# A change to a kernel

A Trainium2 kernel in raw Bass. Each change is traced through the code before it is run; then its result is given, and at the end why.

## The inputs

From the reference program:

~~~python
D_MODEL = 1024
BATCH = 1
SEQ = 512
DEPTH = 2
DEC_BATCH = 1
DEC_SEQ = 512
PAST_LEN = 128
N_META = 16
N_MIXERS = 2
N_ATTN_LAYERS = (DEPTH + 1) // 2
N_SSD_LAYERS = DEPTH // 2
EPS = 1e-6
MLA_HEADS = 16
QK_NOPE_DIM = 64
QK_ROPE_DIM = 32
QK_HEAD_DIM = QK_NOPE_DIM + QK_ROPE_DIM
V_HEAD_DIM = 64
Q_LORA_RANK = 384
KV_LORA_RANK = 256
ROPE_BASE = 10000.0
Q_BLOCK = 128
D_INNER = 2 * D_MODEL
SSD_HEAD_DIM = 64
SSD_HEADS = D_INNER // SSD_HEAD_DIM
SSD_GROUPS = 4
HEADS_PER_GROUP = SSD_HEADS // SSD_GROUPS
D_STATE = 128
D_CONV = 5
CONV_DIM = D_INNER + 2 * SSD_GROUPS * D_STATE
CHUNK = 128
META_PAD = CHUNK - N_META
FFN_HIDDEN = -(-8 * D_MODEL // (3 * 256)) * 256
kernel_name = 'hybrid_mla_ssd_encoder'
~~~

The reference program's inputs, by name, type and shape:

~~~text
x_prompt: float32 [1, 512, 1024]
x_sample: float32 [1, 512, 1024]
meta_tokens: float32 [16, 1024]
mix_norm: float32 [2, 1024]
ffn_norm: float32 [2, 1024]
mla_w_in: float32 [1, 1024, 672]
mla_q_norm: float32 [1, 384]
mla_kv_norm: float32 [1, 256]
mla_w_q_up: float32 [1, 384, 1536]
mla_w_kv_up: float32 [1, 256, 2048]
mla_q_head_norm: float32 [1, 96]
mla_k_head_norm: float32 [1, 96]
mla_w_out: float32 [1, 1024, 1024]
ssd_w_in: float32 [1, 1024, 5184]
ssd_conv_w: float32 [1, 5, 3072]
ssd_conv_b: float32 [1, 3072]
ssd_dt_bias: float32 [1, 2, 32]
ssd_a_log: float32 [1, 2, 32]
ssd_d: float32 [1, 32]
ssd_norm: float32 [1, 2048]
ssd_w_out: float32 [1, 2048, 1024]
ffn_w_gate: float32 [2, 1024, 2816]
ffn_w_up: float32 [2, 1024, 2816]
ffn_w_down: float32 [2, 2816, 1024]
final_norm: float32 [1024]
~~~

## The kernel

This version passes the check below. Parts that the changes do not touch are left out, as marked.

~~~python
import math
from contextlib import ExitStack, contextmanager
import numpy as np
import concourse.bass as bass
from concourse import mybir
F32 = mybir.dt.float32
F32R = mybir.dt.float32r
I32 = mybir.dt.int32
ALU = mybir.AluOpType
ACT = mybir.ActivationFunctionType
AX_X = mybir.AxisListType.X
AX_XY = mybir.AxisListType.XY
# ... lines 13 to 17 left out
L = N_META + SEQ
T = NSEQ * L
# ... lines 20 to 25 left out
KD = D_MODEL // P
EPS = 1e-6
HEADS, NOPE, ROPE, VD = 16, 64, 32, 64
QK = NOPE + ROPE
PAIRS = HEADS // 2
Q_RANK, KV_RANK = 384, 256
KQ, KKV = Q_RANK // P, KV_RANK // P
# ... lines 33 to 40 left out
F_STEPS = F_TILES // F_STEP
# ... lines 42 to 46 left out
HALF = 4
GC = HPG * SP_
SCAN = GROUPS * WIN
JOBS = 7
READS = 7
# ... lines 52 to 57 stand in the diff
FACTOR_BANKS = (2, 5)
SOON = 4
TURN_BANKS = (4, 6, 7, 4)
LAST_TURN_BANKS = (0, 1, 3, 4)
CW = 106
KB = 5
KW = NSEQ * KB
QHALF = L // 2
PER_HEAD = NSEQ * KB
A_SCORE, A_TURN, A_OUT, A_PREP, A_STAT = 0, 2, 4, 5, 7
TURN_DVE = 3
RING = 4
# ... lines 70 to 72 left out
U_MLA_IN = KQ + KKV + 1
# ... lines 74 to 80 left out
U0_OUT = U0_PAIR + PAIRS * U_PAIR
# ... lines 82 to 94 left out
KH = KD // 2
PRODUCT_PAIRS = 2 * (F_STEPS - 1)
# ... lines 97 to 101 left out
LAST_PAIR = PRODUCT_PAIRS - 1
def product_order():
    order = []
    for p in range(LAST_PAIR):
# ... lines 106 to 109 left out
    p = LAST_PAIR
# ... lines 111 to 116 left out
UP_TAKEN = {0: 1, 3: 2, 1: 3, 2: 4}
LAST_UP_TAKEN = {3: 1, 0: 2, 1: 3, 2: 4}
PRODUCTS = 7 * PRODUCT_PAIRS
DOWN_ORDER = (1, 5, 6, 3, 7, 2, 4)
DOWN_GROUPS = (F_STEPS - 1) // 2
# ... lines 122 to 127 stand in the diff
    return (base, base + 4) if p % 2 == 0 else (base + 3, base + 5)
def step_down(u0, i):
    return u0 + PLAIN + 6 * i + 1 if i < F_STEPS - 1 else u0 + PLAIN + 6 * i
# ... lines 131 to 137 stand in the diff
    def __init__(self, k, u0, v0):
        self.first, self.u0, self.v0, self.down = k == 0, u0, v0, v0 + PLAIN - 2
        self.w = L if self.first else SEQ
        self.n = NSEQ * self.w
        self.gain = ("ffn0", "ffn1")[k]
        self.parts = 2 if self.first else 1
        self.products = product_order()
        if not self.first:
            self.products += [(PRODUCT_PAIRS + sp, k) for sp in range(DOWN_PAIRS) for k in DOWN_ORDER]
        self.at = {x: t for t, x in enumerate(self.products)}
        self.ready = {5: 1, 7: 2, 6: 3, 4: 4} if self.first else {6: 1, 5: 2, 7: 3, 4: 4}
    def taken(self, p, q):
        if self.first or p % 2 == 0:
            return 4 * p + (LAST_TAKEN if p == LAST_PAIR else TAKEN)[q]
        return 4 * p + (LAST_UP_TAKEN if p == LAST_PAIR else UP_TAKEN)[q]
    def cut(self, ap):
        return ap.rearrange("p (h n) -> p h n", h=self.parts)
# ... lines 155 to 164 left out
for _name, _w in (("mix0", KD), ("ffn0", KD), ("mix1", KD), ("ffn1", KD), ("final", KD),
                  ("q_norm", KQ), ("kv_norm", KKV), ("q_head", 2), ("k_nope", 1), ("k_rope", 1),
# ... lines 167 to 180 left out
class Counts:
# ... lines 182 to 189 left out
    def want(self, sem, k=1):
        self.seen[sem.name] = self.seen.get(sem.name, 0) + k
        return self._value(0, sem)
    def ahead(self, sem, k=1):
        return self._value(0, sem) + k
    def adds(self, sem, k=1):
        self.made[sem.name] = self.made.get(sem.name, 0) + k
        return k
    def given(self, sem):
        assert self.made.get(sem.name, 0) > 0
# ... lines 200 to 223 left out
def prep_orders():
# ... lines 225 to 228 left out
    for j in range(HEADS - 1):
# ... lines 230 to 237 left out
            prep += [("v", nxt // 4, i) for i in range(len(V_PARTS))]
        if nxt % 2 and nxt + 1 < HEADS:
            prep += [("k", (nxt + 1) // 2, s) for s in both]
            stats.append(("k", (nxt + 1) // 2))
# ... lines 242 to 247 stand in the diff
def window_start(w):
    return w // CPS * L + N_META + w % CPS * CK if w < WIN else (w - WIN) * L
def real(ap):
    return seqs(ap)[:, :, N_META:]
def encoder(nc, tensors):
# ... lines 253 to 263 left out
    opd_d = nc.dram_tensor("opd", (OPERANDS, DOWN_GROUPS, P, F_STEP * SEQ), F32, kind="Internal").ap()
    keys_d = nc.dram_tensor("keyf", (PAIRS, 2 * KW, CW), F32, kind="Internal").ap()
# ... lines 266 to 269 left out
    H = sb("H", [P, KD, T])
# ... lines 271 to 280 left out
    MX, SSUM, SINV = (sb(n, [CW, RING]) for n in ("MX", "SSUM", "SINV"))
# ... lines 282 to 300 left out
    with ExitStack() as s:
        Chi, Clo = sb("Chi", [P, KQ + KKV, T], F32R, s), sb("Clo", [P, KQ + KKV, T], F32R, s)
# ... lines 303 to 306 left out
        with ExitStack() as s2:
            QR = sb("QR", [P, T], F32, s2)
            PR = [sb(f"PR{k}", [CW, L], F32, s2) for k in range(2)]
# ... lines 310 to 313 left out
    with ExitStack() as s:
        Ohi, Olo = sb("Ohi", [P, KD, T], F32R, s), sb("Olo", [P, KD, T], F32R, s)
    with ExitStack() as s:
# ... lines 317 to 323 left out
        with ExitStack() as s2:
            TFS.append([sb(f"TF{k}r", [P, 2, KH, SEQ], F32, s2) for k in range(1, 4)])
            SUMS = [[sb(n, [P, KH * P], F32, s2) for n in ("S1r", "S4r", "O6")]]
# ... lines 327 to 383 left out
        f.sg, f.hq = ([f.quarter(t, q) for q in range(4)] for t in ((GATE, SILU), (HID, SQ)))
# ... lines 385 to 445 left out
    PS = base.enter_context(nc.psum_tensor("PS", [P, 8, 512], F32))
# ... lines 447 to 479 left out
    hi_ready, u_ready = sem("hi_ready"), sem("u_ready")
# ... lines 481 to 484 left out
    prep_full, prep_taken, stats_full, stats_taken = (sem(n) for n in ("prep_full", "prep_taken", "stats_full", "stats_taken"))
# ... lines 486 to 489 left out
    sc_full, nb_ready, p_full, pt_full = (sem(n) for n in ("sc_full", "nb_ready", "p_full", "pt_full"))
    pt_vector, pt_scalar, rinv_ready = sem("pt_vector"), sem("pt_scalar"), sem("rinv_ready")
    ov_full, o_evicted, w_high = sem("ov_full"), sem("o_evicted"), sem("w_high")
    o_split = sem("o_split")
# ... lines 494 to 522 left out
    def _(sp):
# ... lines 524 to 629 left out
        def save_quadrant(f, p, q):
            sp.wait_ge(f.quad_taken.sem, f.quad_taken.at(f.taken(p, q)))
            tiles = hid_d[F_STEP * (p // 2 + 1):F_STEP * (p // 2 + 2)]
            sp.dma_start(f.quarter(tiles, q), f.hq[q]).then_inc(f.quad_out[q].sem, 16)
        def load_down(f, n):
# ... lines 635 to 638 left out
            for k in range(2):
                if n < 2:
                    sp.wait_ge(f.low_made.sem, f.low_made.at(f.at[LAST_PAIR, ((5, 2), (7, 4))[n][k]] + 1))
# ... lines 642 to 644 left out
        def load_factor_quarter(f, p, q):
            g, h = divmod(p - PRODUCT_PAIRS, 2)
# ... lines 647 to 650 left out
        def save_operand(f, p, k):
            i, at = p // 2, f.hq[{1: 0, 5: 1, 7: 2, 3: 3, 4: 1}.get(k, 0)]
            if k in (1, 2, 3):
                sp.wait_ge(f.quad_taken.sem, f.quad_taken.at(f.taken(p, {1: 0, 2: 2, 3: 3}[k])))
            else:
                sp.wait_ge(f.sum_taken.sem, f.sum_taken.at(4 * i + {5: 1, 7: 2, 6: 3, 4: 4}[k]))
            out = {1: f.quad_out[0], 5: f.quad_out[1], 4: f.quad_out[1], 7: f.quad_out[2], 3: f.quad_out[3],
                   6: f.t2_out, 2: f.b21_out}[k]
            sp.dma_start(opd_d[DOWN_ORDER.index(k), i // F_STEP][:, i % F_STEP * SEQ:(i % F_STEP + 1) * SEQ],
                         f.sg[2] if k == 2 else SUMS[1][2][:] if k == 6 else at).then_inc(out.sem, 16)
        def load_operand(f, g, o):
            k, steps = DOWN_ORDER[o], F_STEP * (g + 1)
            if g > 1:
                sp.wait_ge(f.prod_done.sem, f.prod_done.at(f.at[PRODUCT_PAIRS + 2 * g - 3, k] + 1))
            elif g or k == 4:
                sp.wait_ge(f.prod_done.sem, f.prod_done.at(PRODUCTS))
            else:
                sp.wait_ge(f.prod_done.sem, f.prod_done.at(f.at[LAST_PAIR, (6, 5, 7)[o // 2]] + 1))
# ... lines 669 to 673 left out
        def load_last_group(f):
            for k in range(F_STEP):
                sp.wait_ge(f.prod_done.sem, f.prod_done.at(f.at[PRODUCT_PAIRS + DOWN_PAIRS - 3, DOWN_ORDER[k]] + 1))
                sp.dma_start(f.plain_hidden[1][:, k, :].bitcast(F32), f.tile(hid_d[k])).then_inc(f.hid_in[k].sem, 16)
        def load_factors_down(f):
            for p in range(LAST_PAIR, PRODUCT_PAIRS + DOWN_PAIRS):
                g, h = divmod(p - PRODUCT_PAIRS, 2)
                for i, (k, q) in enumerate(((6, 0), (7, 2), (2, 1), (4, 3))):
                    sp.wait_ge(f.low_made.sem, f.low_made.at(f.at[p, k] + 1))
                    if p == LAST_PAIR and i == 0:
                        sp.wait_ge(f.sum_made.sem, f.sum_made.at(4 * PRODUCT_PAIRS))
                    if p + 1 < PRODUCT_PAIRS + DOWN_PAIRS:
                        load_factor_quarter(f, p + 1, q)
                    elif i in (2, 3):
                        load(step_down(f.u0, 0) + i - 2, (f.down + i) % 2)
# ... lines 689 to 694 stand in the diff
                if p == LAST_PAIR:
                    for o in range(OPERANDS - 1):
# ... lines 697 to 703 stand in the diff
        def load_hidden(f, g):
            if g == 0:
                sp.wait_ge(f.plain_out.sem, f.plain_out.at(16 * F_STEP))
                sp.wait_ge(f.prod_done.sem, f.prod_done.at(f.at[LAST_PAIR, 6] + 1))
            elif g == 1:
                sp.wait_ge(f.prod_done.sem, f.prod_done.at(len(f.products)))
            elif g < GROUPS_DOWN - 1:
# ... lines 711 to 716 left out
        def load_feed(f):
# ... lines 718 to 722 left out
            for p in range(PRODUCT_PAIRS if f.first else LAST_PAIR):
                more = p < LAST_PAIR
# ... lines 725 to 728 left out
                elif more:
# ... lines 730 to 740 left out
                if p and p % 2 == 0:
                    if f.first:
                        save_quadrant(f, p - 1, 1)
                    else:
                        save_operand(f, p - 1, 5)
                        save_operand(f, p - 1, 7)
# ... lines 747 to 749 left out
                if not f.first:
                    for k in (1, 3) if p % 2 else (6, 2, 4) if p else ():
                        save_operand(f, p - 1 + p % 2, k)
                elif p % 2:
# ... lines 754 to 762 left out
            save_quadrant(f, LAST_PAIR, 2)
            save_quadrant(f, LAST_PAIR, 1)
# ... lines 765 to 770 left out
        sp.wait_ge(qs_ready, HEADS)
# ... lines 772 to 810 left out
        for k in range(KD):
            sp.wait_ge(out_ready, k + 1)
            sp.dma_start(real_half(out_d[k], 1), real_half(H[:, k, :], 1)).then_inc(out_done, 16)
        sp.wait_ge(out_done, 16 * NSEQ * KD)
    @block.gpsimd
    def _(pool):
        c = Counts()
        def split(s, loads=1):
# ... lines 819 to 823 left out
            pool.tensor_tensor(Wlo[s][:], Wraw[s][:], Whi[s][:].bitcast(F32), ALU.subtract)\
# ... lines 825 to 843 left out
        pool.tensor_tensor(Whi[s][:, 0:2 * KKV], Wraw[s][:, 0:2 * KKV],
                           ones.unsqueeze(1).broadcast_to([P, 2 * KKV, P]), ALU.mult)\
            .then_inc(pool_steps, c.adds(pool_steps))
        pool.wait_ge(pool_steps, c.given(pool_steps))
        pool.tensor_tensor(Wlo[s][:, 0:2 * KKV], Wraw[s][:, 0:2 * KKV], Whi[s][:, 0:2 * KKV].bitcast(F32),
                           ALU.subtract).then_inc(w_full[s], c.adds(w_full[s]))
        for j in range(HEADS):
# ... lines 851 to 854 left out
        def low_factor(f, j):
            p, k = f.products[j]
            pool.wait_ge(f.high_made.sem, f.high_made.at(j + 1))
            pool.tensor_tensor(f.oplo[j % SLOTS], FIRST_S2 if (p, k) == (0, 6) else f.factors[k],
                               f.ophi[j % SLOTS].bitcast(F32), ALU.subtract).then_inc(f.low_made.sem, 1)
        def factor_sums(f, p):
# ... lines 861 to 865 left out
            pool.tensor_tensor(r21, r11, r21, ALU.subtract).then_inc(f.sum_made.sem, 1)
            pool.wait_ge(f.sum_made.sem, f.sum_made.at(4 * p + 2))
            pool.tensor_tensor(r11 if p else FIRST_S2, f.s1, r11, ALU.subtract).then_inc(f.sum_made.sem, 1)
        def fourth_sum(f, p):
# ... lines 870 to 872 left out
            pool.tensor_tensor(f.s4, f.raw[1], f.raw[0] if p else FIRST_S2, ALU.subtract).then_inc(f.sum_made.sem, 1)
        def split_feed(f):
            factor_sums(f, 0)
            fourth_sum(f, 0)
            for j, (p, k) in enumerate(f.products):
                if k == 6 and 0 < p < PRODUCT_PAIRS:
                    factor_sums(f, p)
                if 0 < p < PRODUCT_PAIRS and k == (5 if p == LAST_PAIR else 6):
                    fourth_sum(f, p)
                low_factor(f, j)
                if k == 1 and p >= PRODUCT_PAIRS:
                    factor_sums(f, p)
                    fourth_sum(f, p)
            for n in range(F_TILES if f.first else F_STEP):
# ... lines 887 to 892 stand in the diff
        for v in range(V_Z, V_OUT):
            split(v % 2, 2)
        def low_part(n):
            s = (V_OUT + n) % 2
            pool.wait_ge(raw_full[s], c.want(raw_full[s], 16))
            pool.wait_ge(whi_ready, n + 1)
            pool.tensor_tensor(Wlo[s][:], Wraw[s][:], Whi[s][:].bitcast(F32), ALU.subtract)\
# ... lines 900 to 980 left out
    def _(pe):
        c = Counts()
        now = {"slot": None, "release": None}
        def mm(out, lhsT, rhs, start=True, stop=True):
            ins = pe.matmul(out, lhsT, rhs, start=start, stop=stop, skip_group_check=True)
            if now["release"] is not None:
                ins.then_inc(w_free[now["release"]], c.adds(w_free[now["release"]]))
                now["release"] = None
            return ins
# ... lines 990 to 1005 left out
        def real_product(out, blocks, Xhi, Xlo, kts, at, ready=None, inside=None):
# ... lines 1007 to 1059 left out
        pe.wait_ge(u_ready, c.want(u_ready, KQ + KKV))
        def wait_prep(*use):
            n = PREP[use]
            if n:
                pe.wait_ge(prep_taken, n)
# ... lines 1065 to 1082 left out
        def project_k(p, s, bank=A_PREP):
# ... lines 1084 to 1088 left out
            project(pair(bank), s, range(2 * KQ, 2 * KQ + KKV), range(KQ, KQ + KKV)).then_inc(prep_full, 1)
        def project_q(x, s, part, bank=A_PREP):
            now["slot"] = unit_qk(x // 2) % 2
            of = range(x % 2 * KQ, x % 2 * KQ + KQ)
            if part == 0:
                if x:
                    wait_prep("q", x, s)
                project(pair(bank), s, of, range(KQ), 0, 5)
                return
            project(pair(bank), s, of, range(KQ), 5).then_inc(prep_full, 1)
            if x % 2 and s:
                now["release"] = now["slot"]
        def project_v(g, part, bank=A_PREP):
# ... lines 1102 to 1106 left out
            for w in range(*V_PARTS[part]):
                i = w - V_PARTS[part][0]
                for kt in range(KKV):
                    for p, (Xs, W) in enumerate(((Chi, Whi), (Chi, Wlo), (Clo, Whi))):
                        ins = mm(PS[0:CW, bank + i // 2, i % 2 * 2 * P:(i % 2 + 1) * 2 * P],
                                 Xs[:, KQ + kt, key_start(w):key_start(w) + CW], W[s][:, kt:2 * KKV:KKV, :],
                                 start=(kt == 0 and p == 0), stop=(kt == KKV - 1 and p == 2))
# ... lines 1114 to 1116 left out
        def spread(out, s, factor):
            for w, lo, hi in pieces[s]:
                at = key_start(w) - s * L
                ins = mm(out[:, lo // QHALF, lo % QHALF:lo % QHALF + hi - lo],
# ... lines 1121 to 1144 left out
        def turn_outputs(p, s):
            pe.wait_ge(o_evicted, 2 * PER_HEAD * p + PER_HEAD + KB * (s + 1))
            wait_prep("o", p, s)
            for b in range(KB):
                ins = pe.transpose(PS[:, A_PREP + b // 4, b % 4 * CW:(b % 4 + 1) * CW], O[p % 2][:, KB * s + b, :],
                                   ident[0:CW, 0:CW])
            ins.then_inc(prep_full, 1)
# ... lines 1152 to 1165 stand in the diff
            pe.wait_ge(p_full, t + 1)
            if t:
                pe.wait_ge(pt_vector, t)
                pe.wait_ge(pt_scalar, t)
            for b in range(KB):
                ins = pe.transpose(PS[0:CW, A_TURN + b // TURN_DVE, b % TURN_DVE * CW:(b % TURN_DVE + 1) * CW],
                                   PR[t % 2][:, key_start(b):key_start(b) + CW], ident[0:CW, 0:CW])
                if b in (TURN_DVE - 1, KB - 1):
                    ins.then_inc(pt_full, 1)
        def outputs(t):
            x, n = divmod(t, PER_HEAD)
# ... lines 1177 to 1180 left out
            if t % (4 * PER_HEAD) == 0:
                pe.wait_ge(prep_taken, PREP["v", x // 4, len(V_PARTS) - 1] + 1)
# ... lines 1183 to 1195 left out
        for n in range(NB):
            ins = mm(PS[:, 4 + n, 0:NT], pair_sum, CF[0][:, n * NT:(n + 1) * NT])
# ... lines 1198 to 1201 left out
        for s in range(NSEQ):
            pe.wait_ge(prep_taken, PREP["k", 0, s] + 1)
# ... lines 1204 to 1208 left out
        pe.wait_ge(prep_taken, PREP["q", 0, 1] + 1)
# ... lines 1210 to 1220 left out
        pe.wait_ge(prep_taken, PREP["ks", 0, 0] + 1)
        project_v(0, 3)
        for j in range(HEADS):
            nxt = j + 1
            for n in range(PER_HEAD):
                t = j * PER_HEAD + n
# ... lines 1227 to 1231 left out
                if nxt < HEADS:
# ... lines 1233 to 1261 left out
        def feed_forward(f, b0):
# ... lines 1263 to 1326 left out
            def down_product(t):
# ... lines 1328 to 1332 left out
                if sp % 2 == 0:
                    pe.wait_ge(f.operand_ready.sem, f.operand_ready.at(OPERANDS * g + o + 1))
                for x in range(2):
# ... lines 1336 to 1340 left out
                    elif (k, x) == (2, 0):
                        pe.wait_ge(f.sum_taken.sem, f.sum_taken.at(4 * (LAST_PAIR // 2) + 2))
# ... lines 1343 to 1353 left out
            def last_group():
                hi, lo = f.plain_hidden
                for m in range(KD):
# ... lines 1357 to 1360 left out
                    if m == 1:
                        pe.wait_ge(f.added.sem, f.added.at(FACTOR_TIMES * DOWN_PAIRS))
# ... lines 1363 to 1375 left out
            def down_group(n):
# ... lines 1377 to 1380 left out
                for m in range(KD):
# ... lines 1382 to 1385 left out
                    if n == 0 and m < 2:
                        pe.wait_ge(f.quad_taken.sem, f.quad_taken.at(f.taken(LAST_PAIR, 0 if m else 2)))
# ... lines 1388 to 1519 left out
        def cumulative_sums():
# ... lines 1521 to 1529 left out
            mm(PS[:, 6, 0:WINS * SHEADS], lower, A[:, 1].rearrange("p w h -> p (w h)")).then_inc(tab_full, 1)
# ... lines 1531 to 1589 left out
        def chunk_state(i, q):
# ... lines 1591 to 1594 left out
            mm(PS[:, bank, :], BTOK[i % 2][:, c_, :], XW[(JOBS * i + q) % 2][:]).then_inc(s_full, 1)
        def read_state(i, k, state):
            mm(PS[:, 5, :], CCH[i % 2][:, k * CK:(k + 1) * CK], state).then_inc(o_full, 1)
# ... lines 1598 to 1741 left out
    def _(act):
# ... lines 1743 to 1752 left out
        def gain_and_squares(gain, ready):
            for k in range(KD):
                ready(k)
                act.activation(Uhi[:, k, :], H[:, k, :], ACT.Copy, scale=col(gain, k))\
                    .then_inc(hi_ready, c.adds(hi_ready))
# ... lines 1758 to 1760 left out
        for k in range(KD):
            act.dma_start(H[:, k, :], x_d[k]).then_inc(x_in[k], 16)
# ... lines 1763 to 1768 left out
        for k in range(KD):
            act.wait_ge(x_in[k], c.want(x_in[k], 16))
            act.activation(Uhi[:, k, :], H[:, k, :], ACT.Copy, scale=col("mix0", k))\
                .then_inc(hi_ready, c.adds(hi_ready))
# ... lines 1773 to 1778 left out
        for m in range(KQ + KKV):
# ... lines 1780 to 1786 left out
            gain = col("q_norm", m) if m < KQ else col("kv_norm", m - KQ)
            act.activation(Chi[:, m, :], CF[b][:], ACT.Copy, scale=gain).then_inc(hi_ready, c.adds(hi_ready))
            squares(CF[b][:], sum_ready if m in (KQ - 1, KQ + KKV - 1) else sq_free)
# ... lines 1790 to 1801 left out
        def take_k(p, s, bank=A_PREP):
            halves = pair(bank)
            act.wait_ge(prep_full, PREP["k", p, s] + 1)
# ... lines 1805 to 1810 left out
            act.activation(of_seq(KR[0][0:NOPE, :], s), halves[0:NOPE], ACT.Copy, scale=col("k_nope")[0:NOPE])\
                .then_inc(prep_taken, 1)
        def take_q(x, s, bank=A_PREP):
            act.wait_ge(prep_full, PREP["q", x, s] + 1)
# ... lines 1815 to 1817 left out
            act.activation(of_seq(QR[:], s), pair(bank), ACT.Copy).then_inc(prep_taken, 1)
            act.wait_ge(prep_taken, PREP["q", x, s] + 1)
# ... lines 1820 to 1822 left out
        def high_q(x):
            act.wait_ge(q_turned, x + 1)
            if x >= 2:
                act.wait_ge(sc_full, (x - 1) * PER_HEAD)
            act.activation(QHI[x % 2][:], QR[:], ACT.Copy).then_inc(q_hi, 1)
        def high_k(x):
            if x:
                act.wait_ge(k_scaled, 2 * x)
            else:
                act.wait_ge(prep_taken, PREP["ks", 0, 1] + 1)
            if x >= 2:
                act.wait_ge(sc_full, (x - 1) * PER_HEAD)
            act.activation(KHI[x % 2][:], SS[:], ACT.Copy).then_inc(k_hi, 1)
        def high_weights(j):
            u = split_unit(j)
            s, n = u % 2, 2 * KKV if j % 4 == 2 else BLK
# ... lines 1839 to 1849 left out
                .then_inc(pt_scalar, 1)
        def exponentials_of(t):
            x, w = divmod(t, PER_HEAD)
            act.wait_ge(nb_ready, t + 1)
            if t >= 2:
# ... lines 1855 to 1861 stand in the diff
            x, w = divmod(t, PER_HEAD)
            act.wait_ge(ov_full, t + 1)
            act.wait_ge(rinv_ready, t + 1)
            if w == 0 and x >= 4:
                act.wait_ge(prep_full, PREP["o", x // 2 - 2, 1] + 1)
            act.activation(O[x // 2 % 2][:, w, x % 2 * VD:(x % 2 + 1) * VD], PS[0:CW, A_OUT, 0:VD], ACT.Copy,
                           scale=SINV[:, t % RING:t % RING + 1]).then_inc(o_evicted, 1)
        def take_outputs_of(p, s):
            act.wait_ge(prep_full, PREP["o", p, s] + 1)
            whole = (KB - 1) * CW
            act.activation(H[:, p, s * L:s * L + whole], PS[:, A_PREP, 0:whole], ACT.Copy)\
                .then_inc(act_steps, c.adds(act_steps))
            act.activation(H[:, p, s * L + whole:(s + 1) * L], PS[:, A_PREP + 1, CW - (L - whole):CW], ACT.Copy)\
                .then_inc(prep_taken, 1)
        def high_out(k):
            act.wait_ge(prep_taken, PREP["o", k, 1] + 1)
            act.wait_ge(act_steps, c.given(act_steps))
            act.activation(Ohi[:, k, :], H[:, k, :], ACT.Copy).then_inc(hi_ready, c.adds(hi_ready))
# ... lines 1880 to 1888 left out
        for j in range(HEADS):
            nxt = j + 1
            for n in range(PER_HEAD):
                t = j * PER_HEAD + n
                if nxt < HEADS:
# ... lines 1894 to 1898 left out
                    if nxt % 2 and nxt + 1 < HEADS and 7 <= n < 9:
                        take_k((nxt + 1) // 2, n - 7)
                elif n == 9:
                    take_outputs_of(PAIRS - 1, 0)
# ... lines 1903 to 1908 left out
                if nxt < HEADS:
# ... lines 1910 to 1913 left out
                elif n < PAIRS - 1:
# ... lines 1915 to 1917 left out
        t = HEADS * PER_HEAD
# ... lines 1919 to 1921 left out
        take_outputs_of(PAIRS - 1, 1)
        high_out(PAIRS - 1)
        act.wait_ge(o_split, c.want(o_split, KD))
        act.wait_ge(hi_ready, c.given(hi_ready))
        for k in range(KD):
            act.dma_start(H[:, k, :], x_d[k]).then_inc(x_in[k], 16)
# ... lines 1928 to 1964 left out
        def tap(f, t):
# ... lines 1966 to 1980 left out
            act.activation(f.cut((f.sg, f.hq)[p % 2][q]), f.bank(p, k), ACT.Copy).then_inc(f.tapped.sem, 1)
        def quadrant_silu(f, p, q):
            act.wait_ge(f.quad_taken.sem, f.quad_taken.at(f.taken(p, q)))
            act.activation(f.sg[q], f.sg[q], ACT.Silu).then_inc(f.quad_silu.sem, 1)
        def down_operand(f, g, o):
# ... lines 1986 to 1988 left out
            if g or o:
                act.wait_ge(f.operand_ready.sem, f.operand_ready.at(OPERANDS * g + o))
# ... lines 1991 to 1995 left out
        def feed_products(f):
# ... lines 1997 to 2021 left out
            for n in range(GROUPS_DOWN if f.first else 0):
                hi, lo = f.hidden[n]
                for k in range(min(HG, F_TILES - HG * n)):
                    act.wait_ge(f.hid_in[k].sem, f.hid_in[k].at(16 * (n + 1)))
                    if n == 0 and k == 0:
                        act.wait_ge(f.prod_done.sem, f.prod_done.at(f.at[LAST_PAIR, 5] + 1))
# ... lines 2028 to 2043 left out
        for k in range(KD):
            act.wait_ge(h_ready, c.want(h_ready))
            act.activation(Uhi[:, k, :], H[:, k, :], ACT.Copy, scale=col("mix1", k))\
                .then_inc(hi_ready, c.adds(hi_ready))
# ... lines 2048 to 2052 left out
        act.wait_ge(hi_ready, c.given(hi_ready))
# ... lines 2054 to 2080 left out
        for t in range(CONV_TILES + 1):
# ... lines 2082 to 2087 left out
            if t < KD:
                act.dma_start(saved_d[t], H[:, t, :]).then_inc(h_saved, 16)
# ... lines 2090 to 2099 left out
        act.activation(ROWS[:, 1], ROWS[:, 1], ACT.Exp).then_inc(exp_out, 1)
        act.wait_ge(exp_in, 1)
        act.activation(E1[:], E1[:], ACT.Exp, scale=-1.0).then_inc(exp_out, 1)
# ... lines 2103 to 2106 left out
        act.activation(E1[:], LND[:], ACT.Exp, scale=-1.0).then_inc(exp_out, 1)
        take_gates(1)
        act.wait_ge(exp_in, 3)
        act.activation(EXPC[:], CS_[:], ACT.Exp).then_inc(exp_out, 1)
        act.wait_ge(exp_in, 4)
        act.activation(WST[:, 0], WST[:, 0], ACT.Exp).then_inc(exp_out, 1)
        act.activation(WST[:, 1, 0:WIN], WST[:, 1, 0:WIN], ACT.Exp).then_inc(exp_out, 1)
        act.activation(DECAY[:], TOT[:], ACT.Exp).then_inc(exp_out, 1)
# ... lines 2115 to 2145 left out
        def exponentials(n):
            for h in range(2):
                act.wait_ge(cp_done, 2 * n + h + 1)
                act.activation(half(n, h), half(n, h), ACT.Exp).then_inc(e_ready, 1)
# ... lines 2150 to 2173 left out
        def high_half(s, k):
            act.wait_ge(h_ready, c.want(h_ready))
            act.activation(real_half(Uhi[:, k, :], s), real_half(H[:, k, :], s), ACT.Copy, scale=col("ffn1", k))\
                .then_inc(hi_ready, c.adds(hi_ready))
# ... lines 2178 to 2240 left out
        for s in range(NSEQ):
            act.wait_ge(h_half, s + 1)
            act.activation(real_half(SQRING[1][:], s), real_half(H[:, KD - 1, :], s), ACT.Square).then_inc(sq_half, 1)
# ... lines 2244 to 2250 left out
        for k in (0, 1, 4, 2, 5, 3, 6, 7):
# ... lines 2252 to 2255 left out
            act.dma_start(real_half(out_d[k], 0), real_half(H[:, k, :], 0)).then_inc(out_done, 16)
        act.wait_ge(out_done, 16 * NSEQ * KD)
    @block.vector
    def _(vec):
# ... lines 2260 to 2275 left out
        def low_u(k, gain):
            vec.wait_ge(hi_ready, c.want(hi_ready))
            vec.scalar_tensor_tensor(Ulo[:, k, :], H[:, k, :], col(gain, k), Uhi[:, k, :].bitcast(F32),
                                     ALU.mult, ALU.subtract).then_inc(u_ready, c.adds(u_ready))
# ... lines 2280 to 2303 left out
        def step(ins):
            ins.then_inc(vec_steps, c.adds(vec_steps))
            vec.wait_ge(vec_steps, c.given(vec_steps))
# ... lines 2307 to 2312 left out
        for m in range(KQ + KKV):
            vec.wait_ge(hi_ready, c.want(hi_ready))
            gain = col("q_norm", m) if m < KQ else col("kv_norm", m - KQ)
            vec.scalar_tensor_tensor(Clo[:, m, :], CF[m % 2][:], gain, Chi[:, m, :].bitcast(F32),
                                     ALU.mult, ALU.subtract).then_inc(u_ready, c.adds(u_ready))
# ... lines 2318 to 2363 left out
        def take_v(g, part, bank=A_PREP):
            w0, w1 = V_PARTS[part]
            vec.wait_ge(prep_full, PREP["v", g, part] + 1)
            if g >= 2:
                vec.wait_ge(ov_full, (4 * g - 4) * PER_HEAD)
            vec.tensor_tensor(V[g % 2][:, w0:w1, :, :].rearrange("p w e n -> p w (e n)"),
# ... lines 2370 to 2372 left out
                .then_inc(prep_taken, 1)
# ... lines 2374 to 2386 left out
        def query_factors(x, part):
            y = tok(K_QS + x % 2)
            if part == 0:
# ... lines 2390 to 2393 left out
                if x >= 2:
                    vec.wait_ge(p_full, (x - 1) * PER_HEAD)
# ... lines 2396 to 2409 left out
        def scale_first_keys(s, bank):
            vec.wait_ge(prep_full, PREP["ks", 0, s] + 1)
            vec.wait_ge(stats_full, STATS["k", 0] + 1)
            vec.tensor_tensor(of_seq(SS[:], s), of_seq(KR[0][:], s), pair(bank), ALU.mult).then_inc(prep_taken, 1)
        def scale_keys(x):
            vec.wait_ge(ks_in, 16 * x)
            vec.wait_ge(prep_taken, PREP["k", x // 2, 1] + 1)
# ... lines 2417 to 2425 left out
        def low_q(x):
            vec.wait_ge(q_hi, x + 1)
            vec.wait_ge(q_turned, x + 1)
            vec.tensor_tensor(QLO[x % 2][:], QR[:], QHI[x % 2][:].bitcast(F32), ALU.subtract).then_inc(q_lo, 1)
        def low_k(x):
            vec.wait_ge(k_hi, x + 1)
            vec.tensor_tensor(KLO[x % 2][:], SS[:], KHI[x % 2][:].bitcast(F32), ALU.subtract).then_inc(k_lo, 1)
        def low_weights(j):
            u = split_unit(j)
            s, n = u % 2, 2 * KKV if j % 4 == 2 else BLK
            vec.wait_ge(w_high, u - U0_PAIR - 1)
            vec.tensor_tensor(Wlo[s][:, 0:n], Wraw[s][:, 0:n], Whi[s][:, 0:n].bitcast(F32), ALU.subtract)\
                .then_inc(w_full[s], 1)
# ... lines 2439 to 2445 stand in the diff
                              -1.0, ALU.mult, ALU.mult).then_inc(nb_ready, 1)
        def take_turned(t):
            vec.wait_ge(pt_full, 2 * t + 1)
            if t >= 2:
                vec.wait_ge(ov_full, t - 1)
            vec.tensor_copy(PT[t % 2][:, 0:TURN_DVE, :],
                            PS[0:CW, A_TURN, 0:TURN_DVE * CW].rearrange("p (b q) -> p b q", q=CW)).then_inc(pt_vector, 1)
        def invert(t):
            vec.wait_ge(p_full, t + 1)
            if t >= RING:
                vec.wait_ge(o_evicted, t - RING + 1)
            vec.reciprocal(SINV[:, t % RING:t % RING + 1], SSUM[:, t % RING:t % RING + 1]).then_inc(rinv_ready, 1)
        def low_out(k):
            vec.wait_ge(hi_ready, c.want(hi_ready))
            vec.tensor_tensor(Olo[:, k, :], H[:, k, :], Ohi[:, k, :].bitcast(F32), ALU.subtract)\
                .then_inc(o_split, c.adds(o_split))
# ... lines 2462 to 2484 left out
        for j in range(HEADS):
            nxt = j + 1
            for n in range(PER_HEAD):
                t = j * PER_HEAD + n
                if n == 0 and j and j % 4 == 0:
                    take_v(j // 4, len(V_PARTS) - 1)
                if nxt < HEADS and nxt % 4 == 0 and n >= 7:
                    take_v(nxt // 4, n - 7)
                if nxt < HEADS and nxt % 2 == 0 and n == 3:
                    take_factors(nxt // 2)
                if nxt % 2 and nxt + 1 < HEADS and 7 <= n < 9:
# ... lines 2496 to 2501 left out
                if nxt < HEADS:
# ... lines 2503 to 2507 left out
                        turn_queries(nxt)
                    if n == (7 if nxt % 2 else 6):
                        low_q(nxt)
                    if n == (2 if nxt % 2 else 7):
# ... lines 2512 to 2519 stand in the diff
        take_turned(t - 1)
# ... lines 2521 to 2527 stand in the diff
            step(vec.tensor_scalar(v, sums, 1.0 / width, EPS, ALU.mult, ALU.add))
            rsqrt(r, v, tmp)
        def add_to_h(m, b, final):
            vec.wait_ge(to_vector[b], c.want(to_vector[b]))
            ins = vec.tensor_tensor(banks(H[:, m, :]), banks(H[:, m, :]), group(b), ALU.add)
# ... lines 2533 to 2543 left out
        def turned(f, dst, k, s, sub):
            return vec.scalar_tensor_tensor(dst, f.half(H[:, k, :], s), col(f.gain, k), sub, ALU.mult, ALU.subtract)
# ... lines 2546 to 2551 left out
        def third_difference(f):
            vec.wait_ge(f.t2_made.sem, f.t2_made.at(KH))
            vec.tensor_tensor(f.exact[7], f.exact[6], f.exact[7], ALU.subtract).then_inc(f.t3_made.sem, 1)
# ... lines 2555 to 2559 left out
        def low_operand(f, k):
            hi, lo = f.operands[k]
            vec.wait_ge(f.t_high.sem, f.t_high.at({5: 1, 6: 2, 7: 3, 4: 4}[k]))
            vec.tensor_tensor(lo, f.exact[k], hi.bitcast(F32), ALU.subtract).then_inc(f.t_ready.sem, 1)
# ... lines 2564 to 2581 left out
        def take_quadrant(f, p, q):
            k = ENDS[q]
            of, at, by = f.bank(p, 5 if q == 3 else k), f.cut((f.sg, f.hq)[p % 2][q]), f.cut(f.half(RMS, q % 2))
# ... lines 2585 to 2598 left out
            assert f.first or q in (0, 3)
            vec.tensor_tensor(at, ps, f.cut(f.sg[q]), ALU.mult).then_inc(f.quad_taken.sem, 1)
        def low_hidden(f, n, k):
            hi, lo = f.hidden[n] if f.first else f.plain_hidden
            vec.wait_ge(f.down_high.sem, f.down_high.at((HG * n if f.first else 0) + k + 1))
            vec.tensor_tensor(lo[:, k, :], lo[:, k, :].bitcast(F32), hi[:, k, :].bitcast(F32), ALU.subtract)\
                .then_inc(f.down_ready.sem, 1)
        def add_down(f, m, g, final):
            vec.wait_ge(to_vector[g], c.want(to_vector[g]))
            h = f.rows(H[:, m, :])
# ... lines 2609 to 2615 left out
        def take_up_b12(f, p):
            i, of, x = p // 2, f.bank(p, 3), PS[:, 2:3, :]
            vec.wait_ge(f.prod_done.sem, f.prod_done.at(f.at[p, 3] + 1))
            vec.wait_ge(f.tapped.sem, f.tapped.at(3 * p + 2))
            step(vec.tensor_tensor(of, f.cut(f.hq[1]), of, ALU.add))
            step(vec.tensor_tensor(x, of, f.cut(f.half(RMS, 1)), ALU.mult))
            vec.wait_ge(f.quad_silu.sem, f.quad_silu.at(4 * i + TAKEN[1]))
# ... lines 2623 to 2634 stand in the diff
            vec.tensor_tensor(t2, t3, b11, ALU.add).then_inc(f.sum_taken.sem, 1)
        def take_up_b21(f, p):
            i, of, b21 = p // 2, f.bank(p, 4), f.cut(f.sg[2])
            vec.wait_ge(f.prod_done.sem, f.prod_done.at(f.at[p, 4] + 1))
# ... lines 2639 to 2644 stand in the diff
            vec.tensor_tensor(f.cut(f.hq[1]), b21, f.cut(SUMS[1][2][:]), ALU.subtract).then_inc(f.sum_taken.sem, 1)
        def low_down(f, g, o):
            hi, lo = f.down_operands[g % 2][o]
            vec.wait_ge(f.operand_staged.sem, f.operand_staged.at(OPERANDS * g + o + 1))
            vec.tensor_tensor(lo, PS[:, 0:F_STEP, :], hi.bitcast(F32), ALU.subtract).then_inc(f.operand_ready.sem, 1)
        def add_product(f, sp, k):
            to = {1: ((0, 0),), 5: ((1, 1),), 6: ((0, 1),), 3: ((0, 1),), 7: ((1, 1),), 2: ((0, 0),), 4: ((1, 0),)}[k]
            for x in range(2):
                for row, s in to:
                    n, h = added_at(sp, k, x), f.half(H[:, HALF * (sp % 2) + 2 * row + x, :], s)
                    done = f.prod_done if x else f.half_done
                    vec.wait_ge(done.sem, done.at(f.at[PRODUCT_PAIRS + sp, k] + 1) if x else
                                done.at(OPERANDS * sp + DOWN_ORDER.index(k) + 1))
# ... lines 2658 to 2660 left out
        def last_tiles(f, b, after):
# ... lines 2662 to 2669 left out
            for s, ready in enumerate((tail_half, to_vector[b])):
                vec.wait_ge(ready, c.want(ready))
                h = real_half(H[:, KD - 1, :], s)
# ... lines 2673 to 2677 left out
        def first_feed(f, after):
            for p in range(LAST_PAIR):
                for q in (0, 3, 2, 1):
                    take_quadrant(f, p, q)
            take_quadrant(f, LAST_PAIR, 3)
            low_hidden(f, 0, 0)
            low_hidden(f, 0, 1)
            take_quadrant(f, LAST_PAIR, 2)
            low_hidden(f, 0, 2)
            low_hidden(f, 0, 3)
            for q in (0, 1):
                take_quadrant(f, LAST_PAIR, q)
# ... lines 2690 to 2698 left out
        def second_feed(f, after):
            for p in range(LAST_PAIR):
# ... lines 2701 to 2709 left out
            p = LAST_PAIR
# ... lines 2711 to 2719 left out
            add_product(f, 0, 5)
            low_down(f, 0, 4)
            add_product(f, 0, 6)
            take_up_b21(f, p)
# ... lines 2724 to 2730 stand in the diff
                if t in lows:
                    low_down(f, *lows[t])
                if t in LAST_GROUP_TIMES:
                    low_hidden(f, GROUPS_DOWN - 1, LAST_GROUP_TIMES.index(t))
            vec.wait_ge(f.added.sem, f.added.at(FACTOR_TIMES * DOWN_PAIRS))
# ... lines 2736 to 2765 left out
        for at, n, bank, x in ((0, WIN, 7, 0), (WIN, NSEQ, 6, 2 * SHEADS)):
# ... lines 2767 to 2825 left out
        at = WINS * SHEADS
# ... lines 2827 to 2930 left out
        def low_rows(r, j):
            vec.wait_ge(t_hi, CPS * r + j + 1)
            vec.scalar_tensor_tensor(YTlo[:, j, :], PS[:, turn_bank(r, j), :],
                                     col("ssd_norm", r // NSEQ * TILES_PER_GROUP + j),
                                     YThi[:, j, :].bitcast(F32), ALU.mult, ALU.subtract).then_inc(t_taken, 1)
# ... lines 2936 to 2968 left out
        def low_half(s, k):
            vec.wait_ge(hi_ready, c.want(hi_ready))
# ... lines 2971 to 3218 left out
~~~

## The check

Each version is built for the chip and then run in the instruction-level simulator with its race detector on. The run must end, and the outputs must be finite and agree with the reference within bounds. A version can fail by a data race, a semaphore race, a deadlock, NaN or inf, wrong values, a read of memory that it has not written, or a refusal by the build. The simulator fills memory that was never written with NaN and refuses most reads of bytes that still belong to an earlier tile.

## Change 1, to the kernel above

~~~diff
--- before.py
+++ after.py
@@ -52,6 +52,8 @@
 YSLOTS = 5
 HBACK = 4
 SUMS_TO_FFN1 = 6
+HIGHS_TO_OUT = KD + KQ + KKV
+POOL_OUT = 5
 ROWS_TO_FFN1 = 6
 WHI_TO_FFN1 = 36
 DVE_TILES = 4
@@ -122,6 +124,7 @@
 DOWN_PAIRS = 2 * DOWN_GROUPS
 OPERANDS = len(DOWN_ORDER)
 FACTOR_TIMES = 2 * OPERANDS
+OPERAND_SLOTS = (3, 6, 8, 10, 12, 14, 16)
 LAST_GROUP_TIMES = [PRODUCTS + FACTOR_TIMES * (DOWN_GROUPS - 1) + n for n in (8, 10)]
 def pair_units(u0, p):
     base = u0 + PLAIN + 6 * (p // 2)
@@ -131,7 +134,7 @@
 def quarter_loads(p):
     return p + 1 + max(p + 1 - PRODUCT_PAIRS, 0)
 def operand_time(g, o):
-    return PRODUCTS + o - 4 if g == 0 else PRODUCTS + FACTOR_TIMES * (g - 1) + 4 + 2 * o
+    return PRODUCTS + o - 4 if g == 0 else PRODUCTS + FACTOR_TIMES * (g - 1) + OPERAND_SLOTS[o]
 def added_at(sp, k, x):
     return FACTOR_TIMES * sp + 2 * DOWN_ORDER.index(k) + x + 1
 class Feed:
@@ -242,6 +245,9 @@
     prep += [("o", PAIRS - 1, s) for s in range(NSEQ)]
     return {n: i for i, n in enumerate(prep)}, {n: i for i, n in enumerate(stats)}
 PREP, STATS = prep_orders()
+def score_bank(t):
+    n = t - (HEADS - 1) * PER_HEAD
+    return A_PREP if n in (1, 3, 5, 7) else A_SCORE
 def split_unit(j):
     u = U0_PAIR + 3 * (j // 4) + 2 + j % 4
     return u if j % 4 < 3 and u < U0_PAIR + 3 * PAIRS // 2 else None
@@ -689,6 +695,9 @@
                     if p == PRODUCT_PAIRS and i == 0:
                         save_operand(f, LAST_PAIR, 1)
                         load_operand(f, 0, OPERANDS - 1)
+                    if p == PRODUCT_PAIRS and i == 2:
+                        save_operand(f, LAST_PAIR, 5)
+                        save_operand(f, LAST_PAIR, 7)
                     o = 4 * h + i
                     if p >= PRODUCT_PAIRS and g + 1 < DOWN_GROUPS and o < OPERANDS:
                         load_operand(f, g + 1, o)
@@ -697,7 +706,7 @@
                         load_operand(f, 0, o)
                     save_operand(f, LAST_PAIR, 3)
                 if p == PRODUCT_PAIRS:
-                    for k in (5, 7, 6, 2, 4):
+                    for k in (2, 6, 4):
                         save_operand(f, LAST_PAIR, k)
                 if p == PRODUCT_PAIRS + DOWN_PAIRS - 2:
                     load_last_group(f)
@@ -887,6 +896,9 @@
                 if n < 2:
                     pool.wait_ge(f.prod_done.sem, f.prod_done.at(len(f.products) - 3 + 3 * n))
                 split((f.down + n) % 2, 2 if f.first and n < HG * (GROUPS_DOWN - 1) else 1)
+        for k in range(POOL_OUT):
+            pool.wait_ge(hi_ready, HIGHS_TO_OUT + k + 1)
+            pool.tensor_tensor(Olo[:, k, :], H[:, k, :], Ohi[:, k, :].bitcast(F32), ALU.subtract).then_inc(o_split, 1)
         split_units(U0_OUT, U_OUT + PLAIN)
         split_feed(feeds[0])
         split_units(U0_DT, V_Z - U0_DT)
@@ -1152,14 +1164,16 @@
         def scores(t):
             x, n = divmod(t, PER_HEAD)
             if t:
-                pe.wait_ge(p_full, t)
+                pe.wait_ge(p_full, t - (score_bank(t) != score_bank(t - 1)))
+            if (x, n) == (HEADS - 1, 1):
+                pe.wait_ge(prep_taken, PREP["o", PAIRS - 1, 0])
             if n == 0:
                 for ready in (k_hi, k_lo, q_hi, q_lo):
                     pe.wait_ge(ready, x + 1)
             at, s = key_start(n), n // KB
             for i, (Q, K) in enumerate(((QHI, KHI), (QHI, KLO), (QLO, KHI))):
                 for h in range(2):
-                    ins = mm(PS[0:CW, A_SCORE + h, 0:QHALF], Q[x % 2][:, at:at + CW],
+                    ins = mm(PS[0:CW, score_bank(t) + h, 0:QHALF], Q[x % 2][:, at:at + CW],
                              K[x % 2][:, s * L + h * QHALF:s * L + (h + 1) * QHALF], start=(i == 0), stop=(i == 2))
             ins.then_inc(sc_full, 1)
         def turn_probs(t):
@@ -1855,7 +1869,7 @@
                 act.wait_ge(pt_full, 2 * (t - 1))
             if t >= RING:
                 act.wait_ge(rinv_ready, t - RING + 1)
-            act.activation(PR[t % 2][:].rearrange("p (h n) -> p h n", h=2), PS[0:CW, A_SCORE:A_SCORE + 2, 0:QHALF], ACT.Exp,
+            act.activation(PR[t % 2][:].rearrange("p (h n) -> p h n", h=2), PS[0:CW, score_bank(t):score_bank(t) + 2, 0:QHALF], ACT.Exp,
                            bias=MX[:, t % RING:t % RING + 1], scale=TOK[:, K_QS + x % 2, w:w + 1],
                            accum_out=SSUM[:, t % RING:t % RING + 1]).then_inc(p_full, 1)
         def evict(t):
@@ -2439,7 +2453,7 @@
         def maximum(t):
             x, w = divmod(t, PER_HEAD)
             vec.wait_ge(sc_full, t + 1)
-            step(vec.tensor_reduce(MX[:, t % RING:t % RING + 1], PS[0:CW, A_SCORE:A_SCORE + 2, 0:QHALF], AX_XY, ALU.max))
+            step(vec.tensor_reduce(MX[:, t % RING:t % RING + 1], PS[0:CW, score_bank(t):score_bank(t) + 2, 0:QHALF], AX_XY, ALU.max))
             if w == 0:
                 vec.wait_ge(qs_ready, x + 1)
             vec.tensor_scalar(MX[:, t % RING:t % RING + 1], MX[:, t % RING:t % RING + 1], TOK[:, K_QS + x % 2, w:w + 1],
@@ -2512,8 +2526,6 @@
                         low_k(nxt)
                     if n in ((6, 9) if nxt % 2 else (8, 9)):
                         query_factors(nxt, n == 9)
-                elif 4 <= n < 9:
-                    low_out(n - 4)
                 if j >= 0 and split_unit(j) is not None and n == (2 if j % 2 else 5):
                     low_weights(j)
         t = HEADS * PER_HEAD
@@ -2521,7 +2533,10 @@
         invert(t - 1)
         vec.wait_ge(pt_full, 2 * t)
         vec.wait_ge(ov_full, t)
-        for k in range(5, KD):
+        assert c.want(hi_ready, POOL_OUT) == HIGHS_TO_OUT + POOL_OUT
+        vec.wait_ge(o_split, POOL_OUT)
+        c.adds(o_split, POOL_OUT)
+        for k in range(POOL_OUT, KD):
             low_out(k)
         def window_factor(sums, width, w0=0):
             r, v, tmp = (RT[:, k, w0:w0 + sums.shape[1]] for k in range(3))
@@ -2623,12 +2638,16 @@
             vec.tensor_tensor(x, x, f.cut(f.sg[1]), ALU.mult).then_inc(f.quad_taken.sem, 1)
         def up_sums(f, p):
             i, x, b11, b22 = p // 2, PS[:, 2:3, :], f.cut(f.hq[0]), f.cut(f.hq[3])
-            t1, t3, t2 = f.cut(f.hq[1]), f.cut(f.hq[2]), f.cut(SUMS[1][2][:])
+            t1, t3 = f.cut(f.hq[1]), f.cut(f.hq[2])
             vec.wait_ge(f.quad_taken.sem, f.quad_taken.at(f.taken(p, 1)))
             vec.tensor_tensor(t1, x, b11, ALU.subtract).then_inc(f.sum_taken.sem, 1)
             if i:
                 vec.wait_ge(f.quad_out[2].sem, f.quad_out[2].at(16 * i))
             vec.tensor_tensor(t3, b22, x, ALU.subtract).then_inc(f.sum_taken.sem, 1)
+            if p < LAST_PAIR:
+                third_sum(f, p)
+        def third_sum(f, p):
+            i, b11, t3, t2 = p // 2, f.cut(f.hq[0]), f.cut(f.hq[2]), f.cut(SUMS[1][2][:])
             vec.wait_ge(f.sum_taken.sem, f.sum_taken.at(4 * i + 2))
             if i:
                 vec.wait_ge(f.t2_out.sem, f.t2_out.at(16 * i))
@@ -2639,6 +2658,10 @@
             step(vec.tensor_tensor(of, of, f.cut(f.half(RMS, 0)), ALU.mult))
             vec.wait_ge(f.quad_silu.sem, f.quad_silu.at(4 * i + TAKEN[2]))
             vec.tensor_tensor(b21, of, b21, ALU.mult).then_inc(f.quad_taken.sem, 1)
+            if p < LAST_PAIR:
+                last_sum(f, p)
+        def last_sum(f, p):
+            i, b21 = p // 2, f.cut(f.sg[2])
             vec.wait_ge(f.quad_taken.sem, f.quad_taken.at(f.taken(p, 2)))
             vec.wait_ge(f.sum_taken.sem, f.sum_taken.at(4 * i + 3))
             vec.wait_ge(f.quad_out[1].sem, f.quad_out[1].at(16 * (2 * i + 1)))
@@ -2724,7 +2747,9 @@
             low_down(f, 0, 5)
             add_product(f, 0, 3)
             low_down(f, 0, 6)
-            lows = {operand_time(g, o): (g, o) for g in range(1, DOWN_GROUPS) for o in range(OPERANDS)}
+            third_sum(f, p)
+            last_sum(f, p)
+            lows = {operand_time(g, o) + 1: (g, o) for g in range(1, DOWN_GROUPS) for o in range(OPERANDS)}
             for t in range(f.at[PRODUCT_PAIRS, 7], len(f.products)):
                 p, k = f.products[t]
                 add_product(f, p - PRODUCT_PAIRS, k)
~~~

### Trace

1. The hunks in order.
 - Constants: `HIGHS_TO_OUT` = 8+3+2 = 13, `POOL_OUT` = 5, and `OPERAND_SLOTS`, which replaces offsets 4,6,…,16 by 3,6,8,…,16 in `operand_time`.
 - `score_bank(t)`: in the last head, n = 1, 3, 5, 7 use PSUM banks 5–6 (`A_PREP`); all else uses banks 0–1.
 - SP: operands 5 and 7 of `LAST_PAIR` are saved at i == 2 of pair 20, then 2, 6, 4 after the loop.
 - Pool: five `Olo` subtractions incrementing `o_split`.
 - PE `scores`: a looser `p_full` wait, a new `prep_taken` wait, the bank choice. ScalarE and VectorE read the same chosen bank.
 - VectorE: `low_out(0..4)` removed, an `o_split` wait added; `third_sum` and `last_sum` split off and delayed for `LAST_PAIR`; the `lows` keys move by one.

2. Scores, bank reuse. Head 15 has t = 150..159. The wait is `p_full, t - (score_bank(t) != score_bank(t - 1))`.
 - t=150: same bank as 149, waits 150, so exponential 149 is done.
 - t=151: banks 5–6, waits 150.
 - t=152: banks 0–1, last used by 150, waits 151, which is exponential 150 done.
 - t=153: last user 151, waits 152.
 - t=158: last user 156, waits 157.
 - t=159: same bank as 158, waits 159.
 Each write follows the exponential of the bank's previous scores. That exponential waits `nb_ready, t + 1`, which follows the maximum's read. Both readers are covered.

3. Do banks 5–6 still hold prepared data at t=151? `pe.wait_ge(prep_taken, PREP["o", PAIRS - 1, 0])` demands every entry before the final two, since `prep += [("o", PAIRS - 1, s) ...]` stands last. All earlier users of the bank pair are drained. The printed takes of keys and values for later heads sit under `nxt < HEADS`, so they precede head 15 on their own engines and none depends on scores 151: no cycle shows.

4. Can `turn_outputs(7, 0)` write banks 5–6 while scores 157 are unread? It needs `o_evicted` at 140+10+5 = 155 only, so that wait alone does not cover exponential 157. ScalarE takes this turn at `elif n == 9`. PE order matters: `scores(159)` waits `p_full` 159, and `turn_probs(157)` waits 158; either before the turn covers it. The PE call site is left out. The choice of n up to 7, with 9 kept on banks 0–1, is compatible with a turn at the end of the head; no printed line shows a conflict.

5. Looser PE and the rings. `maximum(t)` writes `MX[t % 4]` after `sc_full` t+1. Scores t waited at least `p_full` t−1, so exponential t−2 is done, beyond t−4. `PR` and `SSUM` keep their own waits in `exponentials_of`. Concurrent engines use 0–1 against 5–6, while turned probabilities use 2–3 and outputs bank 4: no shared bank.

6. Pool and `hi_ready`. ScalarE increments it 8 times for `mix0`, 5 for `Chi`, then once per `Ohi[k]`. Pool's 13+k+1 is therefore `Ohi[k]` written; `high_out` itself waited for the writes of `H[:, k]`. VectorE's own count is 8 (`low_u`) + 5 (`Clo`) = 13, plus 5 = 18, matching the assert. All three operands lie in SBUF, legal for GpSimd.

7. `o_split` now has two producers; can a wait be met by a wrong mix? VectorE waits 5 before its three increments, and only Pool has incremented until then. Values 1–5 are Pool's k = 0..4; 6–8 are VectorE's k = 5..7. ScalarE's `c.want(o_split, KD)` before reloading `H` needs all eight. The sequence is totally ordered.

8. `Olo` is allocated after the MLA stack closes, so it may reuse its bytes. If packed alike, `Olo[0..1]` falls on `Clo[3..4]`, read by key and value projections of earlier heads. Pool's link is through ScalarE's `Ohi[k]` write, and ScalarE has followed `nb_ready` and `sc_full` past those PE reads. What else lay under `Olo[2..4]` is in left-out lines. Pool may write sooner than VectorE's former steps n = 4..8, but no printed live buffer is shown there.

9. Pool stalls for `hi_ready` 18 before `split_units(U0_OUT, ...)`. Those are the output-projection units and the first feed-forward units, needed only after attention; `high_out(4)` does not depend on them. No circular wait.

10. Delayed sums. Take F_STEPS = 11 (22 tiles, F_STEP 2): pair 19, i = 9. `up_sums` makes increments 37 and 38; `third_sum` waits 38 and makes 39; `last_sum` waits 39 and makes 40. `save_operand` uses 5:1, 7:2, 6:3, 4:4, in agreement. PE's `(2, 0)` wait on +2 = 38 concerns bank 2, which of the four sums only the two that remain in `up_sums` read.

11. Is there a deadlock in `last_sum`? It waits `quad_out[1]` at 16·19, meaning operand 5 of i = 9 saved. SP now issues this after `low_made` of product (20, 2), index 145; before, it came after index 146, while VectorE needed it earlier, before `low_down(f, 0, 5)`. The new condition is weaker and its consumer later. `load_operand(f, 0, 6)` stands at i == 0, so `low_down(f, 0, 6)` needs none of the delayed saves. Saves 6 and 4 follow the i loop, so loads for pair 21 are not held by them.

12. Could a load overwrite `hq[0]`, `hq[2]` or `sg[2]` before the late sums? In group 0, operands 0–5 wait on products 6, 5, 7, in pairs by `o // 2`, and operand 6 on `PRODUCTS`, as group 1 does. That pattern fits space of the product operands, not `hq`. Exact addresses are left out. Saves 1, 2 and 7 only read these quarters.

13. Operand times. Group 1 stages at 143,146,…,156; `lows` at 144,147,…,157. The VectorE loop starts at `f.at[20, 7]` = 144, so the first key is met. Group 4 ends at 140+42+16+1 = 199, below 210. Keys never collide: 157, then 158. PE needs (1,0) at 154 and (1,6) at 160. Staging (1,0) at 143 needs `operand_ready` 7, which `low_down(f, 0, 6)` gives before `third_sum`; banks 0–1 are thus read first.

14. Weighing. No certain fault appears. The riskiest access is scores in banks 5–6, closed at entry by the `prep_taken` wait and between uses by `p_full`; the turn's unseen position and `Olo`'s unseen overlap leave some risk of a race. The forecast is a pass.

Verdict before the run: it passes the check (chance of passing: 79 in 100).

### Result

The version passed the check. It also gave the right result on a Trainium2 chip.

## Why change 1 passed

A near version deadlocked:

~~~text
DeadlockException: Deadlock detected!
simulate(): machine quiescent with 14 timeline(s) still parked — deadlock:
  Core 0: DVE waits for ACT, ACT waits for DVE.
  The program has branches, so an instruction said to be still to come may never run.
  Core 0: DVE is stuck at I-35954 (TensorTensor, kernel.py:2672): kap_ready (Sem209) is 22 and must be >= 23. ACT I-29220 (Activation, kernel.py:2005) would add 1, but ACT is stuck at it; 20 more instructions would add to it.
  Core 0: ACT is stuck at I-29220 (Activation, kernel.py:2005): kx_done (Sem216) is 45
~~~

From that version to this one:

~~~diff
--- before.py
+++ after.py
@@ -125,5 +125,5 @@
 OPERANDS = len(DOWN_ORDER)
 FACTOR_TIMES = 2 * OPERANDS
-OPERAND_SLOTS = (3, 6, 8, 10, 13, 15, 17)
+OPERAND_SLOTS = (3, 6, 8, 10, 12, 14, 16)
 LAST_GROUP_TIMES = [PRODUCTS + FACTOR_TIMES * (DOWN_GROUPS - 1) + n for n in (8, 10)]
 def pair_units(u0, p):
~~~

VectorE finds its later `low_down` calls through the dictionary `lows`, keyed by `operand_time(g, o) + 1`, so two operands with one time leave only the second. By the code's arithmetic, groups are `FACTOR_TIMES` = 14 apart and the first slot is 3, so a last slot of 17 meets the next group's first. The passing `OPERAND_SLOTS` ends at 16: (1, 6) falls at 140 + 16 + 1 = 157 and (2, 0) at 140 + 14 + 3 + 1 = 158.

The near version's 17 puts both at 158. `low_down(f, 1, 6)` then vanishes, and `operand_ready` stops at 13. ScalarE, about to stage (2, 0), waits for `OPERANDS * g + o` = 14; VectorE, at (2, 0), waits for `operand_staged` 15. Each waits for the other.

The message shows that circle: DVE needs 23 with 22 present, and the parked Activation would add the missing one. "20 more instructions" fits too: of 35 operands, 14 were staged, one is stuck and 20 remain. The message prints `kap_ready` and `kx_done`, names that the printed code lacks, so reading them as `operand_staged` (from a base of 8) and `operand_ready` is likely, not shown.

The trace in hindsight. Step 13 decided it: "Keys never collide: 157, then 158" is the fact the near version breaks, and its 144, 199 and 210 recount correctly. Step 14 nevertheless named the scores in banks 5–6 as the riskiest access and did not mention that the key spacing, which step 13 gives as 157 and 158, has a margin of one.

Step 4 rested on a turn position in left-out lines, step 8 on an assumed packing, step 12 on unprinted addresses, and step 13 on ScalarE's unprinted staging schedule. The pass settles that the checker met no fault there. The separate chip run gave the right result, but does not prove the unseen orderings.

To carry over. When a schedule table feeds a dictionary keyed by time that keeps one operand per key, check that the last slot stays below the first slot plus the group period; a shared key silently drops one call and the semaphore increment it carried.
